# A change to a kernel

A Trainium2 kernel in raw Bass. Each change is traced through the code before it is run; then its result is given, and at the end why.

## The inputs

From the reference program:

~~~python
D_MODEL = 1024
BATCH = 1
SEQ = 256
DEPTH = 2
MEM_LEN = 256
EPS = 1e-6
CONV_A_WIDTH = D_MODEL // 2
CONV_A_KERNEL = 31
DIL_PATTERNS = ((128, 1), (512, 4), (2048, 16))
DIL_GROUPS = len(DIL_PATTERNS)
DIL_HEADS = 4
DIL_HEAD_DIM = 64
DIL_WIDTH = DIL_GROUPS * DIL_HEADS * DIL_HEAD_DIM
DIL_OUT = DIL_HEADS * DIL_HEAD_DIM
BLOCK = 128
SC_WIDTH = D_MODEL // 2
SC_KERNEL = 3
N_BRANCH = 3
OFF_A = 0
OFF_Q = OFF_A + 2 * CONV_A_WIDTH
OFF_K = OFF_Q + DIL_WIDTH
OFF_V = OFF_K + DIL_WIDTH
OFF_CB = OFF_V + DIL_WIDTH
OFF_CC = OFF_CB + SC_WIDTH
OFF_CH = OFF_CC + SC_WIDTH
OFF_G = OFF_CH + SC_WIDTH
N_IN = OFF_G + N_BRANCH * D_MODEL
XATTN_HEADS = 4
XATTN_HEAD_DIM = D_MODEL // XATTN_HEADS
D_FF = ((8 * D_MODEL // 3 + 255) // 256) * 256
N_EXPERTS = 8
TOP_K = 2
MOE_FF = 7 * D_MODEL // 2
N_DENSE = (DEPTH + 1) // 2
N_MOE = DEPTH // 2
kernel_name = "hybrid_conv_dilated_shortconv_moe_block"
_drawn_inputs = setup_inputs
def setup_inputs(seed: int = 0) -> dict:
    key = jax.random.key(seed)
    ks = iter(jax.random.split(key, 40))
    def nrm(shape, scale):
        return jax.random.normal(next(ks), shape, jnp.float32) * scale
    def gain(shape):
        return 1.0 + nrm(shape, 0.02)
    L = DEPTH
    return {
        "x": nrm((BATCH, SEQ, D_MODEL), 1.0),
        "mem": nrm((BATCH, MEM_LEN, D_MODEL), 1.0),
        "norm_mix_g": gain((L, D_MODEL)),
        "w_in": nrm((L, D_MODEL, N_IN), D_MODEL ** -0.5),
        "b_in": nrm((L, N_IN), 0.02),
        "a_conv_w": nrm((L, CONV_A_KERNEL, CONV_A_WIDTH), CONV_A_KERNEL ** -0.5),
        "a_conv_b": nrm((L, CONV_A_WIDTH), 0.02),
        "a_ln_g": gain((L, CONV_A_WIDTH)),
        "a_ln_b": nrm((L, CONV_A_WIDTH), 0.02),
        "a_w_out": nrm((L, CONV_A_WIDTH, D_MODEL), CONV_A_WIDTH ** -0.5),
        "b_w_out": nrm((L, DIL_OUT, D_MODEL), DIL_OUT ** -0.5),
        "c_conv_w": nrm((L, SC_KERNEL, SC_WIDTH), SC_KERNEL ** -0.5),
        "c_w_out": nrm((L, SC_WIDTH, D_MODEL), SC_WIDTH ** -0.5),
        "w_o": nrm((L, D_MODEL, D_MODEL), D_MODEL ** -0.5),
        "norm_x_g": gain((L, D_MODEL)),
        "norm_mem_g": gain((L, D_MODEL)),
        "xq_w": nrm((L, D_MODEL, D_MODEL), D_MODEL ** -0.5),
        "xk_w": nrm((L, D_MODEL, D_MODEL), D_MODEL ** -0.5),
        "xv_w": nrm((L, D_MODEL, D_MODEL), D_MODEL ** -0.5),
        "xo_w": nrm((L, D_MODEL, D_MODEL), D_MODEL ** -0.5),
        "norm_ffn_g": gain((L, D_MODEL)),
        "ffn_w1": nrm((N_DENSE, D_MODEL, D_FF), D_MODEL ** -0.5),
        "ffn_w3": nrm((N_DENSE, D_MODEL, D_FF), D_MODEL ** -0.5),
        "ffn_w2": nrm((N_DENSE, D_FF, D_MODEL), D_FF ** -0.5),
        "moe_router": nrm((N_MOE, D_MODEL, N_EXPERTS), D_MODEL ** -0.5),
        "moe_w1": nrm((N_MOE, N_EXPERTS, D_MODEL, MOE_FF), D_MODEL ** -0.5),
        "moe_w3": nrm((N_MOE, N_EXPERTS, D_MODEL, MOE_FF), D_MODEL ** -0.5),
        "moe_w2": nrm((N_MOE, N_EXPERTS, MOE_FF, D_MODEL), MOE_FF ** -0.5),
        "final_g": gain((D_MODEL,)),
    }
def setup_inputs(seed=0):
    import zlib
    import numpy as np
    out = dict(_drawn_inputs(seed))
    spreads = {}
    factors = {'a_ln_b': 2.807,
     'norm_x_g': 5.042,
     'norm_mem_g': 4.225,
     'final_g': 7.495,
     'norm_ffn_g': 3.41}
    for name, (base, spread) in spreads.items():
        noise = np.random.default_rng([zlib.crc32(name.encode()), seed]).standard_normal(out[name].shape)
        drawn = base * np.exp(spread * noise) if base else spread * noise
        out[name] = __import__('jax').numpy.asarray(drawn.astype(out[name].dtype))
    for name, factor in factors.items():
        out[name] = (out[name] * factor).astype(out[name].dtype)
    return out
~~~

## The kernel

This version passes the check below. Parts that the changes do not touch are left out, as marked.

~~~python
import concourse.bass as bass
from concourse import mybir
from contextlib import ExitStack
F32 = mybir.dt.float32
F32R = mybir.dt.float32r
BF16 = mybir.dt.bfloat16
U32 = mybir.dt.uint32
I32 = mybir.dt.int32
ALU = mybir.AluOpType
ACT = mybir.ActivationFunctionType
AX = mybir.AxisListType
P = 128
D = 1024
S = 256
DB = D // P
# ... lines 16 to 19 left out
AB = AW // P
# ... lines 21 to 28 left out
RAW, SPLIT = 6, 3
CW = 2048
NEG = -1e30
PLAN = [("agate", 0), ("aval", 0), ("agate", 1), ("aval", 1)]
# ... lines 33 to 38 left out
AT = {what: c for c, what in enumerate(PLAN)}
IN_BLOCK = {"aval": 0, "agate": 2, "q": 4, "k": 7, "v": 10, "cb": 13, "cc": 15, "ch": 17, "ga": 19, "gb": 23, "gc": 27}
C_FFN = len(PLAN)
HEAD_AT = [10, 13, 16, 19]
OT_AT = 23
CONV_C_AT = {17: (0, 1), 20: (2, 3)}
# ... lines 45 to 57 stand in the diff
UNSCALED = (0, 2, 3)
WIDE = ("q", "k", "cb", "cc", "ch", "gc", "gb", "ga", "wo", "xq", "xo")
GATES = [what for what in PLAN if what[0] in ("gc", "gb", "ga") and what != ("ga", 3)]
G_MIX, G_X, G_MEM, G_FFN, A_CB, A_LG, A_LB, C_CW = 0, 16, 32, 48, 64, 72, 80, 88
def trunk(nc, x_cols, mem_cols, columns, b_in, moe_router, final_g, stream, out):
    with ExitStack() as ctx:
        def sb(name, shape, dt=F32):
            return ctx.enter_context(nc.sbuf_tensor(name, shape, dt))
        def sem(name):
            return ctx.enter_context(nc.semaphore(name))
# ... lines 68 to 70 left out
        h_hl = sb("h_hl", [P, DB, 2, S], F32R)
        act_hl = sb("act_hl", [P, 4096], F32R)
        xT = sb("xT", [P, DB, S])
        memhat = sb("memhat", [P, DB, S])
        U = sb("U", [P, 14720])
        par = sb("par", [P, 4, P])
# ... lines 77 to 79 left out
        rstd = sb("rstd", [P, S])
# ... lines 81 to 83 left out
        bank = [psum[:, i, :] for i in range(8)]
# ... lines 85 to 100 left out
        sq, hf = u(0, DB, S), u(2048, DB, S)
        qT, kT = u(0, 6, S), u(1536, 6, S)
        vtok = u(3072, TB, GROUPS * HEADS * DH)
        apad = u(4608, AB, KA - 1 + S)
        aacc, agate = u(5752, AB, S), u(5752, AB, S)
# ... lines 106 to 124 left out
        sil, gf = u(4096, 2, 512), u(5120, 2, 512)
# ... lines 126 to 168 left out
        lo_ready = sem("lo_ready")
        w_used = sem("w_used")
# ... lines 171 to 177 left out
        x_ready = sem("x_ready")
# ... lines 179 to 181 left out
        ss_done = sem("ss_done")
        rt_ready = sem("rt_ready")
# ... lines 184 to 192 stand in the diff
        gated = sem("gated")
        pads = sem("pads")
# ... lines 195 to 228 left out
        def local(n):
            lay = int(n >= BASE[1])
            return lay, n - BASE[lay]
        def kind(n):
            return PLAN[local(n)[1]][0]
# ... lines 234 to 240 left out
        def x_at(q, pair):
            return (x_ready, 4 * q - 4 + pair + 1) if q else (in_x[pair], 16)
        def used_words(n):
# ... lines 244 to 255 stand in the diff
        def summed(n):
            return wide(n) and kind(n) not in ("wo", "xo")
# ... lines 258 to 262 left out
        def gate_at(lay, what):
            return len(GATES) * lay + GATES.index(what) + 1
# ... lines 265 to 271 stand in the diff
                return x_ready, 12 * lay + (0 if kind(n) == "wo" else 4) + PLAN[c][1] + 1
            dense = [BASE[i] + k for i in range(LAYERS) for k in range(C_FFN) if PLAN[k][0] not in ("wo", "xo")]
# ... lines 274 to 280 stand in the diff
            def load(at, src, wait=None, words=CW):
                if wait is not None:
                    sp.wait_ge(lo_ready, wait)
                sp.dma_start(raw[:, at, 0:words], src[:, 0:words]).then_inc(w_raw[at], 16)
            def dense(n):
                load(n % RAW, stream[n], n - RAW + 1 if n >= RAW else None, used_words(n))
            sp.dma_start(par[:, 3, :], columns[:, 3, :]).then_inc(in_gain, 16)
            for n in range(PARTED):
                for i in range(4):
                    words = slice(512 * i, 512 * i + 512)
                    sp.dma_start(raw[:, n, words], stream[n, :, words]).then_inc((in_part[n] + [w_raw[n]])[i], 16)
                if n == 1:
                    sp.dma_start(par[:, 0:3, :], columns[:, 0:3, :]).then_inc(in_par, 16)
            for lay in range(LAYERS):
                b = BASE[lay]
                for c, (what, i) in enumerate(PLAN):
                    n = b + c
                    if c == RAW:
                        if lay == 0:
                            sp.dma_start(memhat[:], mem_cols).then_inc(in_mem, 16)
                            sp.dma_start(router[:], moe_router[0].rearrange("(k p) e -> p k e", p=P)).then_inc(in_rt, 16)
                        else:
                            sp.wait_ge(hf_ready, 16)
                        sp.dma_start(vbias, b_in[lay:lay + 1, 2560:3328].to_broadcast([P, 768])).then_inc(in_vb, 16)
                    if n >= PARTED:
                        dense(n)
                if lay == 0:
                    f = b + C_FFN
                    dense(f)
                    dense(f + 1)
                    with sp.Fori(0, (FFB - 1) // 2) as i:
                        for c in range(6):
                            n0 = f + 2 + c
                            load(n0 % RAW, stream[bass.ds(6 * i + n0, 1)].rearrange("a p w -> p (a w)"), 6 * i + n0 - RAW + 1)
                    dense(f + 3 * FFB - 1)
            def experts(r):
                first = MOE + NE * PER_E * r
                def fetch(e, c):
                    if isinstance(e, int):
                        n = first + PER_E * e + c
                        dst, done, _ = landed(n)
                        if n < EXTRA:
                            sp.wait_ge(lo_ready, n - RAW + 1)
                        src = stream[MOE + PER_E * e + c]
# ... lines 325 to 442 left out
        def _(act):
# ... lines 444 to 448 left out
            def split(n):
                split_at(*landed(n), n, n - SPLIT + 1 if n >= SPLIT else None, used_words(n))
# ... lines 451 to 462 left out
            def raw_hi(q, pair):
# ... lines 464 to 468 left out
                ins.then_inc(xg_hi_s, 1)
            def norm_hi(q, pairs=range(4)):
                for pair in pairs:
                    act.wait_ge(hf_ready, 4 * q + pair + 1)
                    act.activation(h_hl[:, 2 * pair:2 * pair + 2, 0, :], hf[:, 2 * pair:2 * pair + 2, :],
                                   ACT.Copy).then_inc(h_hi_s, 1)
            for i in range(4):
                act.dma_start(xT[:, 2 * i:2 * i + 2, :], x_cols[:, 2 * i:2 * i + 2, :]).then_inc(in_x[i], 16)
# ... lines 477 to 488 left out
            for i in range(4):
# ... lines 490 to 495 stand in the diff
                return par[:, 0, 62 * lay + cblock:62 * lay + cblock + 1]
# ... lines 497 to 509 left out
            def post(n):
                lay, c = local(n)
                b = BASE[lay]
                what, i = PLAN[c]
# ... lines 514 to 520 stand in the diff
                        act.wait_ge(pads, 2 * (lay + 1))
                    if what == "ga":
                        act.wait_ge(gated, 8 * lay + i + 1)
                    first, to = halves(n)[0], whole(lay, what, i)
                    if what == "xq":
                        act.activation(to, first, ACT.Copy).then_inc(half_s, 1)
                    else:
                        for k in range(2):
                            ins = act.activation(to[:, k, :], first[:, k, :], ACT.Identity, bias=bias(lay, 2 * blk + k))
                        ins.then_inc(half_s, 1)
                elif (what, i) == ("ga", 3):
                    act.wait_ge(gated, 8 * lay + i + 1)
                    src = bank[2 * (n % 2)]
                    for k in range(2):
                        ins = act.activation(gates[:, 2 * i + k, :], src[:, 256 * k:256 * k + 256], ACT.Sigmoid,
                                             bias=bias(lay, 2 * blk + k))
# ... lines 537 to 591 left out
                if c == AT["xo", 0] and lay:
# ... lines 593 to 613 stand in the diff
                    what, i = PLAN[c]
                    s_, val = taken(n)
                    act.wait_ge(s_, val)
                    act.activation(whole(lay, what, i), whole(lay, what, i), ACT.Sigmoid).then_inc(sig, 1)
# ... lines 618 to 622 left out
                if n == 6:
                    act.wait_ge(mss_done, 1)
                    s_, val = taken(3)
                    act.wait_ge(s_, val)
                    act.activation(rstd[:], bank[7][:, 0:256], ACT.Sqrt, bias=small[:, 32:33]).then_inc(mrt_ready, 1)
# ... lines 628 to 633 left out
                if c == LN_AT[1]:
                    act.wait_ge(ln_st, 2 * lay + 2)
                    act.activation(rstd[:], bank[LN_BANK[1]][:, 0:256], ACT.Sqrt, scale=float(D) / AW,
                                   bias=small[:, 32:33]).then_inc(ln_rt, 1)
                if c == LN_AT[1] + 1:
                    act.wait_ge(ln_y, lay + 1)
                    for k in range(AB):
                        ins = act.activation(asq[:, k, :], aacc[:, k, :], ACT.Silu,
                                             scale=par[:, 3, A_LG + 4 * lay + k:A_LG + 4 * lay + k + 1],
                                             bias=par[:, 3, A_LB + 4 * lay + k:A_LB + 4 * lay + k + 1])
# ... lines 644 to 646 left out
                if c == MEM_AT[0]:
                    for half in range(2):
                        act.wait_ge(mf_ready, 2 * lay + half + 1)
                        act.activation(m_early[:, 4 * half:4 * half + 4, :], hf[:, 4 * half:4 * half + 4, :],
                                       ACT.Copy).then_inc(m_early_s, 1)
# ... lines 652 to 667 stand in the diff
                    for k in range(3):
# ... lines 669 to 672 left out
                    def steps(i, first):
                        for c in range(6):
                            n0 = f + 2 + c
                            if c == 1 and not first:
                                ffn_half(sil[:, 0, :], 0, 6 * i + f, gate_half)
# ... lines 678 to 692 stand in the diff
                    split(f + 3 * FFB - 1)
                    ffn_half(sil[:, 0, :], 0, f + 3 * FFB - 3, gate_half)
# ... lines 695 to 700 left out
                    for i in range(4):
# ... lines 702 to 707 stand in the diff
                        post(n)
                        split(n + SPLIT)
            act.wait_ge(ss_done, 6)
            act.activation(root_t, bank[6][:, 0:2], ACT.Sqrt, bias=small[:, 32:33]).then_inc(rt_ready, 1)
# ... lines 712 to 830 left out
        def _(dve):
# ... lines 832 to 837 left out
            def split_at(src, n, value, words=CW):
                dve.wait_ge(hi_ready, value)
                dve.tensor_tensor(wlo[:, n % SPLIT, 0:words], src[:, 0:words],
                                  whi[:, n % SPLIT, 0:words].bitcast(F32), ALU.subtract).then_inc(lo_ready, 1)
            def split(n):
                split_at(landed(n)[0], n, n + 1, used_words(n))
            def raw_lo(q, pair):
                dve.wait_ge(xg_hi_s, 4 * UNSCALED.index(q) + pair + 1)
                for c in (2 * pair, 2 * pair + 1):
                    ins = dve.scalar_tensor_tensor(xg_lo[:, c, :], xT[:, c, :], par[:, 3, gain(q) + c:gain(q) + c + 1],
                                                   xg_hi[:, c, :].bitcast(F32), op0=ALU.mult, op1=ALU.subtract)
                ins.then_inc(xg_lo_s, 1)
# ... lines 850 to 869 stand in the diff
            settled()
# ... lines 871 to 878 left out
            def split_part(n, i):
                dve.wait_ge(*((hi_ready, n + 1) if i == 3 else (part_hi, 3 * n + i + 1)))
                words = slice(512 * i, 512 * i + 512)
                dve.tensor_tensor(wlo[:, n, words], raw[:, n, words], whi[:, n, words].bitcast(F32), ALU.subtract)\
                   .then_inc(lo_ready if i == 3 else part_lo, 1)
# ... lines 884 to 886 left out
                split_part(0, i)
# ... lines 888 to 893 stand in the diff
                xb = xT[:, 2 * pair:2 * pair + 2, :]
                if wide(n):
                    first, second = halves(n)
                    mine(dve.tensor_tensor(xb, first, xb, ALU.add))
                    settled()
                    dve.tensor_tensor(xb, second, xb, ALU.add).then_inc(x_ready, 1)
                else:
                    dve.tensor_tensor(xb, bank[2 * (n % 2)][:].rearrange("p (a b) -> p a b", a=2), xb, ALU.add)\
                       .then_inc(x_ready, 1)
            taps = [0, 0]
            def conv_a_ops(lay, count):
                for _ in range(count):
                    k, c = divmod(taps[0] - KA * AB * lay, AB)
                    w = par[:, 1 + lay, 4 * k + c:4 * k + c + 1]
                    src = apad[:, c, k:k + S]
# ... lines 909 to 951 left out
            def gate_out(n, k):
                what, i = PLAN[local(n)[1]]
                to = (merged if what == "cout" else gates)[:, 4 * i + 2 * k:4 * i + 2 * k + 2, :]
                return dve.tensor_tensor(to, bank[2 * (n % 2) + k][:].rearrange("p (a b) -> p a b", a=2), to, ALU.mult)
            def add_out(pair):
                to = merged[:, 2 * pair:2 * pair + 2, :]
                dve.tensor_tensor(to, gates[:, 2 * pair:2 * pair + 2, :], to, ALU.add).then_inc(gated, 1)
            def post(n):
# ... lines 960 to 962 left out
                src = narrow(n)
                if c == LN_AT[1] + 2:
# ... lines 965 to 973 stand in the diff
                    dve.tensor_tensor(apad[:, 2 * i:2 * i + 2, KA - 1:], src[:].rearrange("p (a b) -> p a b", a=2),
# ... lines 975 to 981 stand in the diff
                        mine(dve.scalar_tensor_tensor(dst, dst, par[:, 0, col:col + 1], agate[:, 2 * i + k, :],
                                                      op0=ALU.add, op1=ALU.mult))
                elif summed(n):
                    to = whole(lay, what, i)
                    dve.wait_ge(half_s, half_at(n))
                    dve.tensor_tensor(to, halves(n)[1], to, ALU.add).then_inc(out_dve, 1)
                    if what == "ch":
                        s_, val = taken(n)
                        dve.wait_ge(s_, val)
# ... lines 991 to 1076 left out
                if c == LN_AT[1] + 1:
# ... lines 1078 to 1080 left out
                    dve.tensor_tensor(aacc, aacc, rstd[:].unsqueeze(1).to_broadcast([P, AB, S]), ALU.mult).then_inc(ln_y, 1)
                if c in MEM_AT[1:]:
                    half = MEM_AT.index(c) - 1
                    dve.wait_ge(m_early_s, 2 * lay + half + 1)
                    dve.tensor_tensor(m_lo[:, 4 * half:4 * half + 4, :], hf[:, 4 * half:4 * half + 4, :],
                                      m_early[:, 4 * half:4 * half + 4, :].bitcast(F32), ALU.subtract).then_inc(m_lo_s, 1)
                if c == AT["ga", 3]:
                    for pair in range(4):
                        pr = slice(2 * pair, 2 * pair + 2)
                        dve.wait_ge(mg_hi_s, 4 * lay + pair + 1)
                        dve.tensor_tensor(h_hl[:, pr, 1, :], merged[:, pr, :], h_hl[:, pr, 0, :].bitcast(F32), ALU.subtract)\
                           .then_inc(mg_lo_s, 1)
# ... lines 1093 to 1101 stand in the diff
                        mine(dve.tensor_reduce(small[:, 24 + 2 * i:26 + 2 * i],
                                               bank[4 + i][:].rearrange("p (a b) -> p a b", a=2), AX.X, ALU.max))
# ... lines 1104 to 1114 left out
                if c == AT["xv", 3]:
                    for i in range(4):
                        dve.wait_ge(xo_hi_s, 4 * lay + i + 1)
                        dve.tensor_tensor(h_hl[:, 2 * i:2 * i + 2, 1, :], bank[4 + i][:].rearrange("p (a b) -> p a b", a=2),
# ... lines 1119 to 1146 stand in the diff
                dve.wait_ge(silu_s, i + 1)
                dve.tensor_tensor(gf[:, j, :], gf[:, j, :], sil[:, j, :], ALU.mult).then_inc(g_s, 1)
                dve.wait_ge(g_hi_s, i + 1)
# ... lines 1150 to 1162 stand in the diff
                    for k in range(3):
                        post(f - 3 + k)
                        if k < 2:
                            split(f + k)
                    def steps(i, first):
                        for c in range(6):
                            n0 = f + 2 + c
                            if c == 1:
                                ffn_gate(2 * i, 0, f + 1, first)
# ... lines 1172 to 1182 stand in the diff
                    split(f + 3 * FFB - 1)
                    ffn_gate(FFB - 1, 0)
                    ffn_dve(FFB - 1, 0)
# ... lines 1186 to 1192 stand in the diff
                        dve.tensor_tensor(xb, bank[4 + i][:].rearrange("p (a b) -> p a b", a=2), xb, ALU.add)\
                           .then_inc(x_ready, 1)
                        if i:
                            raw_lo(3, i - 1)
# ... lines 1197 to 1202 stand in the diff
                        post(n)
                        if n < MOE - 1:
# ... lines 1205 to 1376 left out
        def _(pe):
            def three(o, st, mv, start, stop, **kw):
                pe.matmul(o, st[0], mv[0], start=start, stop=False, **kw)
                pe.matmul(o, st[0], mv[1], start=False, stop=False, **kw)
                return pe.matmul(o, st[1], mv[0], start=False, stop=stop, **kw)
            def wt(n, k, cols, at, width):
                return tuple(w[:, n % SPLIT, k * cols + at:k * cols + at + width] for w in (whi, wlo))
            def parts(hi, lo, k):
                return hi[:, k, :], lo[:, k, :]
# ... lines 1386 to 1388 left out
            h_parts, xg_parts = (h_hl[:, :, 0, :], h_hl[:, :, 1, :]), (xg_hi, xg_lo)
            h_hi, h_lo = h_parts
# ... lines 1391 to 1397 stand in the diff
                free(n)
                for o in range(2):
                    if o and midway:
                        midway()
                    for k in range(DB):
                        if parts_ready and o == 0 and k % 2 == 0:
                            pe.wait_ge(parts_ready[0], parts_ready[1] + k // 2 + 1)
                        if wide(n):
                            ins = both(bank[2 * (n % 2) + o], wt(n, k, 256, 128 * o, 128), h_hl[:, k, :, :],
                                       k == 0, k == DB - 1)
                        else:
                            ins = three(narrow(n)[:, 256 * o:256 * o + 256], wt(n, k, 256, 128 * o, 128),
                                        parts(*of, k), k == 0, k == DB - 1)
                ins.then_inc(w_used, 1)
            def opening_in(n, q, to, midway=None):
                if n >= PARTED:
                    pe.wait_ge(lo_ready, n + 1)
                for ks in ((0, 1), (2, 3), (4, 5), (6, 7)):
                    part = ks[0] // 2
                    if n < PARTED:
                        pe.wait_ge(*((lo_ready, n + 1) if part == 3 else (part_lo, 3 * n + part + 1)))
                    pe.wait_ge(xg_lo_s, 4 * UNSCALED.index(q) + part + 1)
                    for o in range(2):
                        if o and ks[-1] == DB - 1 and midway:
                            midway()
                        for k in ks:
                            ins = three(to[:, 256 * o:256 * o + 256], wt(n, k, 256, 128 * o, 128), parts(*xg_parts, k),
                                        k == 0 and o == 0, k == DB - 1, skip_group_check=True)
                ins.then_inc(w_used, 1)
# ... lines 1427 to 1468 left out
            def norm(q):
                for pair in range(4):
                    norm_pair(q, pair)
# ... lines 1472 to 1474 left out
            def scores(lay, h):
# ... lines 1476 to 1481 stand in the diff
                    pe.matmul(bank[4][:, P * g:P * g + P], q_[:, 0:P], k_[:, 0:P], start=True, stop=True)
# ... lines 1483 to 1494 left out
            def weigh(lay, h):
                k = 4 * lay + h
                pe.wait_ge(pT_ready, k + 1)
                if h == 0:
                    s_, val = taken(BASE[lay] + AT["v", 2])
                    pe.wait_ge(s_, val)
# ... lines 1501 to 1509 left out
            def route_pair(pair):
                if pair == 0:
                    pe.wait_ge(in_rt, 16)
                pe.wait_ge(hf_ready, 20 + pair + 1)
# ... lines 1514 to 1526 left out
            for lay in range(LAYERS):
# ... lines 1528 to 1533 stand in the diff
                    for h in range(HEADS):
# ... lines 1535 to 1604 left out
                    elif what == "bout":
# ... lines 1606 to 1615 stand in the diff
                    elif (what, i) == ("wo", 0):
# ... lines 1617 to 1623 left out
                    else:
# ... lines 1625 to 1637 stand in the diff
                    def down(n0, value, steps, j, last=False):
                        pe.wait_ge(lo_ready, value)
                        pe.wait_ge(g_lo_s, steps)
                        for o in range(DB):
                            for k in range(2):
                                hid = tuple(a[j][:, 256 * k:256 * k + 256] for a in (g_hi, g_lo))
                                ins = three(bank[4 + o // 2][:, 256 * (o % 2):256 * (o % 2) + 256],
# ... lines 1645 to 1659 stand in the diff
                        pe.wait_ge(up_raw, 1)
                        for o in range(4):
                            pe.matmul(bank[4 + o][:], zeros[:, 0:P], zeros, start=True, stop=False, skip_group_check=True)
# ... lines 1663 to 1673 stand in the diff
                        steps(i, False)
# ... lines 1675 to 1748 left out
                def up(c, e, o):
                    n0 = first + c
                    half = c % 2
                    pe.wait_ge(lo_ready, PER_E * e + n0 + 1)
                    for k in range(4):
                        tok = tuple(a[:, P * (4 * half + k):P * (4 * half + k) + P] for a in (he_hi, he_lo))
                        ins = three(o, tok, wt(n0, k, 512, 0, 512), half == 0 and k == 0, half == 1 and k == 3)
                    ins.then_inc(w_used, 1)
# ... lines 1757 to 1881 left out
    for lay in range(LAYERS):
# ... lines 1883 to 1885 left out
        for c, (what, i) in enumerate(PLAN):
# ... lines 1887 to 1926 left out
    for lay in range(LAYERS):
# ... lines 1928 to 1952 left out
~~~

## The check

Each version is built for the chip and then run in the instruction-level simulator with its race detector on. The run must end, and the outputs must be finite and agree with the reference within bounds. A version can fail by a data race, a semaphore race, a deadlock, NaN or inf, wrong values, a read of memory that it has not written, or a refusal by the build. The simulator fills memory that was never written with NaN and refuses most reads of bytes that still belong to an earlier tile. The race detector takes semaphore waits and drains, with what follows from them, as order. Queue order serves between TensorE's matmuls and transposes, except in the row-tile case below; on another engine it does not order a compute instruction's write after an earlier compute instruction's read, whatever the distance. It also counts as data races, when nothing orders them, two engines on one PSUM bank and 32-partition quadrant, reads included; two matmuls from different row tiles of one tiling mode into one bank and quadrant; and two Pool instructions in which different Q7 cores both read or both write the same 16 partitions, the cores being counted from each operand's start partition. A wait on an engine's compute instruction covers its earlier compute instructions. Most reads of SBUF or PSUM bytes last written under another tensor's name are refused, padding included.

## Change 1, to the kernel above

~~~diff
--- before.py
+++ after.py
@@ -45,13 +45,14 @@
 C_AT = 21
 LN_AT = (29, 30)
 MEM_AT = (32, 33, 35)
-CONV_A_AT = dict(zip(range(3, 28), (6, 6, 6, 4, 6, 6, 6, 3, 4, 6, 4, 6, 9, 3, 0, 6, 5, 0, 5, 6, 3, 6, 6, 6, 6)))
+CONV_A_AT = dict(zip(range(3, 28), (2, 6, 6, 4, 7, 7, 7, 3, 4, 6, 4, 6, 9, 3, 0, 6, 5, 0, 5, 6, 3, 6, 6, 6, 7)))
 BASE = [0, 57 + 3 * FFB]
 WT_BANK, FINAL_BANK = (0, 1, 4, 5), (2, 3, 7, 0)
 ROW_ORDER, ROW_BANK, XT_BANK = (0, 2, 1, 3), (2, 4, 5, 1), (0, 7, 7, 7)
 MOE = BASE[1] + 57
 PER_E = 6 * FSTEPS
 PARTED = 3
+RAW_CHUNKS, RAW_BANK = 6, (0, 2, 1, 3, 0, 2)
 EXTRAS = 3
 EXTRA = MOE + NE * PER_E - EXTRAS
 SUMMED = (0, 1, 2, 3, 4)
@@ -184,9 +185,9 @@
         hf_ready = sem("hf_ready")
         h_hi_s = sem("h_hi_s")
         h_lo_s = sem("h_lo_s")
-        xg_hi_s, xg_lo_s, a_sig, sig, half_s, gate_half, up_half, gate_raw, up_raw, ff_done = (
-            sem(s_) for s_ in ("xg_hi_s", "xg_lo_s", "a_sig", "sig", "half_s", "gate_half", "up_half", "gate_raw", "up_raw",
-                               "ff_done"))
+        xg_hi_s, xg_lo_s, raw_end, sig, half_s, gate_half, up_half, gate_raw, up_raw, ff_part = (
+            sem(s_) for s_ in ("xg_hi_s", "xg_lo_s", "raw_end", "sig", "half_s", "gate_half", "up_half", "gate_raw", "up_raw",
+                               "ff_part"))
         mf_ready, m_early_s, m_hi_s, m_lo_s = sem("mf_ready"), sem("m_early_s"), sem("m_hi_s"), sem("m_lo_s")
         out_act = sem("out_act")
         out_dve = sem("out_dve")
@@ -244,12 +245,12 @@
             return 1024 if local(n)[1] < len(PLAN) and kind(n) == "bout" else CW
         def unscaled(n):
             lay, c = local(n)
-            return 3 * lay in UNSCALED and c < 4
+            return 3 * lay in UNSCALED and c < RAW_CHUNKS
         def wide(n):
             what = PLAN[local(n)[1]]
-            return what[0] in WIDE and what not in (("ga", 3), ("xo", 2), ("xo", 3))
+            return what[0] in WIDE and not unscaled(n) and what not in (("ga", 3), ("xo", 2), ("xo", 3))
         def narrow(n):
-            return bank[(0, 2, 1, 3)[local(n)[1]] if unscaled(n) else 2 * (n % 2)]
+            return bank[RAW_BANK[local(n)[1]] if unscaled(n) else 2 * (n % 2)]
         def halves(n):
             two = psum[:, 2 * (n % 2):2 * (n % 2) + 2, :]
             return two[:, :, 0:256], two[:, :, 256:512]
@@ -265,7 +266,7 @@
         def gain(q):
             return (G_MIX, G_X, G_FFN)[q % 3] + 8 * (q // 3)
         def by_vector(n):
-            return wide(n) or kind(n) in ("agate", "aval", "v", "cout", "bout", "aout")
+            return wide(n) or unscaled(n) or kind(n) in ("v", "cout", "bout", "aout")
         def taken(n):
             lay, c = local(n)
             if kind(n) in ("wo", "xo"):
@@ -274,7 +275,7 @@
             mine = by_vector(n)
             return (out_dve if mine else out_act), sum(1 for m in dense if m <= n and by_vector(m) == mine)
         def norm_bank(q):
-            return bank[3 if q == 3 else 7]
+            return bank[7]
         LN_BANK = (5, 6)
         @block.sync
         def _(sp):
@@ -490,6 +491,7 @@
                 squares(0, i)
             for i in range(4):
                 split_part(2, i)
+            split(3)
             root(0)
             act.wait_ge(in_par, 16)
             def bias(lay, cblock):
@@ -514,7 +516,7 @@
                 act.wait_ge(w_used, n + 1)
                 if what in IN_BLOCK:
                     blk = IN_BLOCK[what] + i
-                if what == "agate" and unscaled(n):
+                if unscaled(n):
                     pass
                 elif summed(n):
                     if what == "ch":
@@ -593,21 +595,21 @@
                     before_root()
                 if c == AT["xo", 3] and lay == 0:
                     before_root()
+                    split(b + C_FFN + 2)
                     root(2)
-                    split(b + C_FFN + 2)
-                    norm_hi(2)
             def after_split(n):
                 lay, c = local(n)
-                if unscaled(n) and PLAN[c][0] == "agate":
-                    i = PLAN[c][1]
+                if unscaled(n) and PLAN[c][0] in ("agate", "q"):
+                    what, i = PLAN[c]
                     s_, val = taken(n)
                     act.wait_ge(s_, val)
                     for k in range(2):
-                        to = agate[:, 2 * i + k, :]
-                        ins = act.activation(to, to, ACT.Sigmoid, bias=bias(lay, 2 * (IN_BLOCK["agate"] + i) + k))
-                    ins.then_inc(a_sig, 1)
-                if unscaled(n) and c < 2:
-                    norm_hi(3 * lay, (2 * c, 2 * c + 1))
+                        to = (agate if what == "agate" else qT)[:, 2 * i + k, :]
+                        ins = act.activation(to, to, ACT.Sigmoid if what == "agate" else ACT.Identity,
+                                             bias=bias(lay, 2 * (IN_BLOCK[what] + i) + k))
+                    ins.then_inc(raw_end, 1)
+                if unscaled(n) and c < 4:
+                    norm_hi(3 * lay, (c,))
                 if PLAN[c][0] == "xo" and lay == 0 and PLAN[c][1] < 3:
                     squares(2, PLAN[c][1])
                 if wide(n) and PLAN[c] in GATES:
@@ -652,16 +654,19 @@
             def ffn_half(to, at, used, done):
                 act.wait_ge(w_used, used)
                 act.activation(to.rearrange("p (a b) -> p a b", a=2), psum[:, at:at + 2, 0:256], ACT.Copy).then_inc(done, 1)
-            def ffn_act(i, j):
+            def ffn_act(i, j, first=False):
                 act.wait_ge(gate_raw, i + 1)
                 act.activation(sil[:, j, :], sil[:, j, :], ACT.Silu).then_inc(silu_s, 1)
                 act.wait_ge(g_s, i + 1)
+                if first:
+                    act.wait_ge(ff_part, 1)
                 act.activation(g_hi[j], gf[:, j, :], ACT.Copy).then_inc(g_hi_s, 1)
             for lay in range(LAYERS):
                 b = BASE[lay]
                 for n in range(b + SPLIT, b + C_FFN):
                     post(n - SPLIT)
-                    split(n)
+                    if n > b + SPLIT:
+                        split(n)
                     after_split(n - SPLIT)
                 if lay == 0:
                     f = b + C_FFN
@@ -678,15 +683,18 @@
                             if c == 2:
                                 if not first:
                                     ffn_half(gf[:, 0, :], 2, 6 * i + f + 1, up_half)
-                                ffn_act(2 * i, 0)
-                            if c == 4:
+                                ffn_act(2 * i, 0, first)
+                            if c == 4 and not first:
                                 ffn_half(sil[:, 1, :], 0, 6 * i + f + 3, gate_half)
                             if c == 5:
-                                ffn_half(gf[:, 1, :], 2, 6 * i + f + 4, up_half)
+                                if not first:
+                                    ffn_half(gf[:, 1, :], 2, 6 * i + f + 4, up_half)
                                 ffn_act(2 * i + 1, 1)
                             if c or not first:
                                 split_at(raw[:, n0 % RAW, :], w_raw[n0 % RAW], 16 * i + 16 * (n0 // RAW + 1), n0,
                                          6 * i + n0 - SPLIT + 1)
+                            if first and c < 4:
+                                norm_hi(2, (c,))
                     steps(0, True)
                     with act.Fori(1, (FFB - 1) // 2) as i:
                         steps(i, False)
@@ -702,6 +710,7 @@
                         squares(3, i)
                     before_root()
                     split(BASE[1] + 2)
+                    split(BASE[1] + 3)
                     root(3)
                 else:
                     for n in range(MOE - SPLIT, MOE):
@@ -850,20 +859,29 @@
             def reciprocal_root(q):
                 dve.wait_ge(rt_ready, q + 1)
                 mine(dve.reciprocal(rstd[:], rstd[:]))
-            def normalise(q, parts, pairs=range(4)):
+            def scaled(q, pair):
                 settled()
-                pairs = list(pairs)
-                for pair in pairs + [pairs[-1] + 1]:
-                    if pair in pairs:
-                        for c in (2 * pair, 2 * pair + 1):
-                            ins = dve.scalar_tensor_tensor(hf[:, c, :], xT[:, c, :], par[:, 3, gain(q) + c:gain(q) + c + 1],
-                                                           rstd[:], op0=ALU.mult, op1=ALU.mult)
-                        ins.then_inc(hf_ready, 1)
-                    if pair > pairs[0] and parts:
-                        dve.wait_ge(h_hi_s, 4 * q + pair)
-                        pr = slice(2 * pair - 2, 2 * pair)
-                        dve.tensor_tensor(h_hl[:, pr, 1, :], hf[:, pr, :], h_hl[:, pr, 0, :].bitcast(F32), ALU.subtract)\
-                           .then_inc(h_lo_s, 1)
+                for c in (2 * pair, 2 * pair + 1):
+                    ins = dve.scalar_tensor_tensor(hf[:, c, :], xT[:, c, :], par[:, 3, gain(q) + c:gain(q) + c + 1],
+                                                   rstd[:], op0=ALU.mult, op1=ALU.mult)
+                ins.then_inc(hf_ready, 1)
+            def scaled_lo(q, pair):
+                dve.wait_ge(h_hi_s, 4 * q + pair + 1)
+                pr = slice(2 * pair, 2 * pair + 2)
+                dve.tensor_tensor(h_hl[:, pr, 1, :], hf[:, pr, :], h_hl[:, pr, 0, :].bitcast(F32), ALU.subtract)\
+                   .then_inc(h_lo_s, 1)
+            def normalise(q, pairs):
+                for pair in pairs:
+                    scaled(q, pair)
+                    if pair > pairs[0]:
+                        scaled_lo(q, pair - 1)
+                scaled_lo(q, pairs[-1])
+            def one_pair(q, c):
+                scaled(q, c)
+                if c:
+                    scaled_lo(q, c - 1)
+                if c == 3:
+                    scaled_lo(q, 3)
             dve.wait_ge(const, 5)
             mine(dve.tensor_scalar(ban[:, 0, :], dist, 0.0, NEG, ALU.is_lt, ALU.mult))
             mine(dve.tensor_scalar(ban[:, 1, :], dist, float(P), NEG, ALU.is_gt, ALU.mult))
@@ -888,6 +906,7 @@
             for n in range(1, PARTED):
                 for i in range(4):
                     split_part(n, i)
+            split(3)
             reciprocal_root(0)
             dve.wait_ge(in_par, 16)
             def residual(n, lay, pair):
@@ -965,9 +984,10 @@
                     dve.wait_ge(a_hi_s, lay + 1)
                     dve.tensor_tensor(a_lo, asq, a_hi.bitcast(F32), ALU.subtract).then_inc(a_lo_s, 1)
                 dve.wait_ge(w_used, n + 1)
-                if what == "agate" and unscaled(n):
+                if unscaled(n) and what != "aval":
                     settled()
-                    dve.tensor_tensor(agate[:, 2 * i:2 * i + 2, :], src[:].rearrange("p (a b) -> p a b", a=2),
+                    dve.tensor_tensor((agate if what == "agate" else qT)[:, 2 * i:2 * i + 2, :],
+                                      src[:].rearrange("p (a b) -> p a b", a=2),
                                       rstd[:].unsqueeze(1).to_broadcast([P, 2, S]), ALU.mult).then_inc(out_dve, 1)
                 elif what == "aval":
                     dve.wait_ge(pads, 2 * (lay + 1))
@@ -975,7 +995,7 @@
                                       rstd[:].unsqueeze(1).to_broadcast([P, 2, S]), ALU.mult).then_inc(out_dve, 1)
                     s_, val = taken(n)
                     dve.wait_ge(s_, val)
-                    dve.wait_ge(a_sig, 2 * lay + i + 1)
+                    dve.wait_ge(raw_end, 4 * lay + i + 1)
                     for k in range(2):
                         dst = apad[:, 2 * i + k, KA - 1:]
                         col = 62 * lay + 2 * (IN_BLOCK[what] + i) + k
@@ -1093,9 +1113,9 @@
                 if c == AT["wo", 3] + 1:
                     dve.wait_ge(m_lo_s, 2 * lay + 2)
                     reciprocal_root(3 * lay + 1)
-                    normalise(3 * lay + 1, True, (0, 1))
+                    normalise(3 * lay + 1, (0, 1))
                 if c == AT["wo", 3] + 2:
-                    normalise(3 * lay + 1, True, (2, 3))
+                    normalise(3 * lay + 1, (2, 3))
                 if c == AT["xv", 0]:
                     for i in range(4):
                         dve.wait_ge(xs_done, 4 * lay + i + 1)
@@ -1119,28 +1139,26 @@
                                           h_hl[:, 2 * i:2 * i + 2, 0, :].bitcast(F32), ALU.subtract).then_inc(xo_lo_s, 1)
                 if c == AT["xo", 3] and lay == 0:
                     raw_lo(2, 3)
+                    split(b + C_FFN + 2)
                     reciprocal_root(2)
-                    normalise(2, True, (0, 1))
-                    split(b + C_FFN + 2)
-                    normalise(2, True, (2, 3))
             def ffn_gate(i, j, used=None, first=False):
                 to = sil[:, j, :].rearrange("p (a b) -> p a b", a=2)
                 if first:
                     dve.wait_ge(w_used, used)
-                    ins = dve.tensor_tensor(to, bank[4][:].rearrange("p (a b) -> p a b", a=2),
+                    ins = dve.tensor_tensor(to, bank[0 if j else 4][:].rearrange("p (a b) -> p a b", a=2),
                                             rstd[:].unsqueeze(1).to_broadcast([P, 2, S]), ALU.mult)
                 else:
-                    dve.wait_ge(gate_half, i)
+                    dve.wait_ge(gate_half, i - 1)
                     ins = dve.tensor_tensor(to, psum[:, 0:2, 256:512], to, ALU.add)
                 ins.then_inc(gate_raw, 1)
             def ffn_dve(i, j, used=None, first=False):
                 to = gf[:, j, :].rearrange("p (a b) -> p a b", a=2)
                 if first:
                     dve.wait_ge(w_used, used)
-                    ins = dve.tensor_tensor(to, bank[5][:].rearrange("p (a b) -> p a b", a=2),
+                    ins = dve.tensor_tensor(to, bank[2 if j else 5][:].rearrange("p (a b) -> p a b", a=2),
                                             rstd[:].unsqueeze(1).to_broadcast([P, 2, S]), ALU.mult)
                 else:
-                    dve.wait_ge(up_half, i)
+                    dve.wait_ge(up_half, i - 1)
                     ins = dve.tensor_tensor(to, psum[:, 2:4, 256:512], to, ALU.add)
                 ins.then_inc(up_raw, 1)
                 dve.wait_ge(up_raw, i + 1)
@@ -1150,13 +1168,14 @@
                 dve.tensor_tensor(g_lo[j], gf[:, j, :], g_hi[j].bitcast(F32), ALU.subtract).then_inc(g_lo_s, 1)
             def after_split(n):
                 lay, c = local(n)
-                if unscaled(n) and c < 2:
-                    normalise(3 * lay, True, (2 * c, 2 * c + 1))
+                if unscaled(n) and c < 4:
+                    one_pair(3 * lay, c)
             for lay in range(LAYERS):
                 b = BASE[lay]
                 for n in range(b + SPLIT, b + C_FFN):
                     post(n - SPLIT)
-                    split(n)
+                    if n > b + SPLIT:
+                        split(n)
                     after_split(n - SPLIT)
                 if lay == 0:
                     f = b + C_FFN
@@ -1172,11 +1191,13 @@
                             if c == 2:
                                 ffn_dve(2 * i, 0, f + 2, first)
                             if c == 4:
-                                ffn_gate(2 * i + 1, 1)
+                                ffn_gate(2 * i + 1, 1, f + 3, first)
                             if c == 5:
-                                ffn_dve(2 * i + 1, 1)
+                                ffn_dve(2 * i + 1, 1, f + 4, first)
                             if c or not first:
                                 split_at(raw[:, n0 % RAW, :], n0, 6 * i + n0 + 1)
+                            if first and c < 4:
+                                one_pair(2, c)
                     steps(0, True)
                     with dve.Fori(1, (FFB - 1) // 2) as i:
                         steps(i, False)
@@ -1186,7 +1207,7 @@
                     split(BASE[1])
                     for i in range(4):
                         if i < 3:
-                            dve.wait_ge(ff_done, i + 1)
+                            dve.wait_ge(ff_part, i + 2)
                         else:
                             dve.wait_ge(w_used, BASE[1])
                         xb = xT[:, 2 * i:2 * i + 2, :]
@@ -1197,6 +1218,7 @@
                     raw_lo(3, 3)
                     split(BASE[1] + 1)
                     split(BASE[1] + 2)
+                    split(BASE[1] + 3)
                     reciprocal_root(3)
                 else:
                     for n in range(MOE - SPLIT, MOE):
@@ -1391,7 +1413,7 @@
             def free(n):
                 lay, c = local(n)
                 if c >= 4:
-                    s_, val = taken(n - 2)
+                    s_, val = taken(n - 4 if unscaled(n) else n - 2)
                     pe.wait_ge(s_, val)
             def chunk_in(n, parts_ready=None, midway=None, of=h_parts):
                 pe.wait_ge(lo_ready, n + 1)
@@ -1476,6 +1498,7 @@
                 if h == 0:
                     s_, val = taken(BASE[lay] + AT["k", 2])
                     pe.wait_ge(s_, val)
+                    pe.wait_ge(raw_end, 4 * lay + 4)
                 for g in range(GROUPS):
                     c, p0 = 2 * g + h // 2, 64 * (h % 2)
                     q_, k_ = qT[p0:p0 + 64, c, :], kT[p0:p0 + 64, c, :]
@@ -1528,6 +1551,8 @@
                 b = BASE[lay]
                 for c, (what, i) in enumerate(PLAN):
                     n = b + c
+                    if c == 2:
+                        norm(3 * lay)
                     if n == 7:
                         pe.wait_ge(msq_sum, 4)
                         stat(msq[:, 0:DB:2, :], DB // 2).then_inc(mss_done, 1)
@@ -1606,10 +1631,10 @@
                         pe.wait_ge(o_lo_s, lay + 1)
                         chunk_out(n, o_hi, o_lo, 2, mean_sum if c == LN_AT[0] + 1 else None)
                     elif c == 0 or n < PARTED:
-                        opening_in(n, 3 * lay, narrow(n), (lambda: norm(3 * lay)) if c == 1 else None)
+                        opening_in(n, 3 * lay, narrow(n))
                     elif unscaled(n):
-                        chunk_in(n, midway=(lambda: norm(3 * lay)) if c == 1 else None, of=xg_parts)
-                    elif c == 4:
+                        chunk_in(n, of=xg_parts)
+                    elif c == RAW_CHUNKS:
                         chunk_in(n, (h_lo_s, 12 * lay))
                     elif c == LN_AT[1] + 1:
                         chunk_in(n, midway=square_sum)
@@ -1625,13 +1650,23 @@
                         chunk_in(n)
                 if lay == 0:
                     f = b + C_FFN
+                    def raw_up(n0, bk, last=False):
+                        pe.wait_ge(lo_ready, n0 + 1)
+                        for j, pair in enumerate((3, 0, 1, 2) if last else range(4)):
+                            for o in range(2):
+                                for k in (2 * pair, 2 * pair + 1):
+                                    ins = three(bank[bk][:, 256 * o:256 * o + 256], wt(n0, k, 256, 128 * o, 128),
+                                                parts(*xg_parts, k), j == o == k % 2 == 0, j == 3 and k % 2 == 1,
+                                                skip_group_check=True)
+                            if last and j == 0:
+                                ins.then_inc(ff_part, 1)
+                        ins.then_inc(w_used, 1)
                     def up(n0, value, bk, evicted, count, first=False):
                         pe.wait_ge(lo_ready, value)
-                        if not first:
-                            pe.wait_ge(evicted, count)
+                        pe.wait_ge(evicted, count)
                         for o in range(2):
                             for k in range(DB):
-                                if first and bk == 0 and o == 0 and k % 2 == 0:
+                                if first and o == 0 and k % 2 == 0:
                                     pe.wait_ge(h_lo_s, 8 + k // 2 + 1)
                                 ins = both(bank[bk + o], wt(n0, k, 256, 128 * o, 128), h_hl[:, k, :, :], k == 0, k == DB - 1)
                         ins.then_inc(w_used, 1)
@@ -1645,15 +1680,10 @@
                                             wt(n0, k, D, P * o, P), hid, False, False,
                                             skip_group_check=True)
                             if last and o % 2 and o < DB - 1:
-                                ins.then_inc(ff_done, 1)
+                                ins.then_inc(ff_part, 1)
                         ins.then_inc(w_used, 1)
                     opening_in(f, 2, bank[4], lambda: norm(2))
-                    pe.wait_ge(lo_ready, f + 2)
-                    for o in range(2):
-                        for k in range(DB):
-                            ins = three(bank[5][:, 256 * o:256 * o + 256], wt(f + 1, k, 256, 128 * o, 128),
-                                        parts(*xg_parts, k), k == 0, k == DB - 1)
-                    ins.then_inc(w_used, 1)
+                    raw_up(f + 1, 5)
                     def clear():
                         pe.wait_ge(z_ready, 1)
                         pe.wait_ge(gate_raw, 1)
@@ -1663,11 +1693,13 @@
                     def steps(i, first):
                         for j in (1, 2):
                             c = 3 * (j - 1)
-                            opening = first and j == 1
-                            up(f + 2 + c, 6 * i + f + 3 + c, 0, gate_raw, 2 * i + j, opening)
-                            up(f + 3 + c, 6 * i + f + 4 + c, 2, up_raw, 2 * i + j, opening)
-                            if opening:
+                            if first and j == 1:
+                                raw_up(f + 2, 0)
+                                raw_up(f + 3, 2, True)
                                 clear()
+                            else:
+                                up(f + 2 + c, 6 * i + f + 3 + c, 0, gate_raw, 2 * i + j, first)
+                                up(f + 3 + c, 6 * i + f + 4 + c, 2, up_raw, 2 * i + j)
                             down(f + 4 + c, 6 * i + f + 5 + c, 2 * i + j, (j - 1) % 2)
                     steps(0, True)
                     with pe.Fori(1, (FFB - 1) // 2) as i:
~~~

### Trace

1. Hunks in order.
- `CONV_A_AT` counts; new `RAW_CHUNKS = 6`, `RAW_BANK = (0, 2, 1, 3, 0, 2)`.
- Semaphores: `a_sig` becomes `raw_end`, `ff_done` becomes `ff_part`.
- `unscaled` covers c < 6; `wide`, `narrow` and `by_vector` follow it. `norm_bank` is always bank 7.
- Act: early `split(3)`; unscaled posts pass; `after_split` handles agate and q and does one pair of `norm_hi` per chunk for c < 4; `ffn_act` waits on `ff_part`; the first FFN steps skip the halves and do `norm_hi(2, (c,))`; early `split(BASE[1] + 3)`.
- Vector: `normalise` is split into `scaled`, `scaled_lo` and `one_pair`; early `split(3)`; q evictions times `rstd`; `raw_end` waits; `one_pair` in `after_split` for c < 4; the FFN's second block comes from banks 0 and 2; residual counts shift; early `split(BASE[1] + 3)`.
- PE: `free` looks back 4 for unscaled chunks; `scores` waits on `raw_end`; `norm` sits before chunk 2; `h_lo_s` waits move to c = 6; `raw_up`; rewritten first FFN steps.

2. Convolution counts. Old: 22 + 21 + 20 + 18 + 16 + 27 = 124. New: (2+6+6+4) = 18, (7+7+7+3) = 24, then 20, 18, 16, (3+6+6+6+7) = 28, also 124 = 31 * 4. The total holds. The body of `conv_a_ops` is mostly left out, so its inner waits cannot be read.

3. Banks of the raw chunks. Chunk 4 writes bank 0 after `taken(0)`, chunk 5 bank 2 after `taken(1)`. Chunk 6 (wide) writes banks 0 and 1 after `taken(4)`; `out_dve` is cumulative, so chunk 2's read of bank 1 is covered. Chunk 7 writes banks 2 and 3 after `taken(5)`, which covers chunk 3. FFB = 2816 / 256 = 11, so `BASE[1]` = 57 + 33 = 90, even, and the parity is the same in layer 1. Closed by `s_, val = taken(n - 4 if unscaled(n) else n - 2)`.

4. Is `rstd` overwritten while q still needs it? At n == 6 Act writes `rstd` after `taken(3)`, but Vector now reads it for chunks 4 and 5. Act's `after_split(5)` comes earlier on Act's own queue and executes `act.wait_ge(s_, val)` for `taken(5)`, which covers Vector's multiply for q1. Closed by that wait.

5. `raw_end`. Each layer gives agate 0, agate 1, q 0, q 1: four increments, all by Act. `aval` waits for `4 * lay + i + 1`, which is 1 and 2, then 5 and 6. `scores` waits for `4 * lay + 4`. This orders Act's bias writes to `qT` before PE reads them.

6. Layer 0 start. PE runs chunks 0 and 1, giving `w_used` 2, then `norm(0)`. Act's `split(3)` needs `w_used` 1 and precedes `root(0)`, so no cycle arises. Vector's `split(3)` needs `hi_ready` 4. In iteration n = 3 neither engine splits and `after_split(0)` does pair 0; n = 4 does `split(4)` then pair 1; n = 5 does `split(5)` then pair 2; n = 6 does `split(6)` then pair 3. In layer 0 the sync queue at c == 6 loads `memhat` and the router without waiting on `hf_ready`. Layer 0 advances; PE's chunk 6 waits for `h_lo_s` 1 to 4, which arrive after `split(6)`.

7. The move to bank 7 for q = 3. The FFN residual for pair 3 is read from bank 7 by Vector. `norm(3)` follows opening chunk 90, which waits for `xg_lo_s` through part 3; Vector issues `raw_lo(3, 3)` after the residual read. That wait covers the read, so no bank conflict follows.

8. First FFN block pair. `raw_up(f + 2, 0)` and `raw_up(f + 3, 2, True)` are evicted by Vector from banks 0 and 2 after `w_used` f+3 and f+4. The first `up`, for f + 5, waits for `gate_raw` 2, and the following one for `up_raw` 2, so both banks are free. `gate_half` now starts with block 2, and `dve.wait_ge(gate_half, i - 1)` asks for 1 there. `ff_part` is 1 after pair 3 of f + 3, then 2, 3 and 4 from the last `down`; the residual waits are `i + 2` = 2, 3, 4. Pair c of q = 2 is normalised at c = 0 to 3, ahead of the PE waits `h_lo_s` 9 to 12. Whether `g_hi[0]` lies on the xg parts is in left-out lines; the `ff_part` wait orders it after the pair 3 reads.

9. Layer 1, the same schedule against the sync queue. The unchanged loading code says, at `if c == RAW:` with RAW = 6 and lay = 1:
`sp.wait_ge(hf_ready, 16)`
then the `vbias` DMA, and only then `dense(n)` for n = 96. Which instruction brings `hf_ready` to 16? Each normalisation adds four, and `norm_hi` waits for `4 * q + pair + 1`; q = 3, pair = 3 gives 16. The router's wait `20 + pair + 1` for q = 5 confirms the numbering. So 16 is the increment in `scaled(3, 3)`.

10. Where is `scaled(3, 3)` on Vector? `one_pair(3 * lay, c)` with c = 3 runs in `after_split(93)`. The loop is
`post(n - SPLIT)`, `if n > b + SPLIT: split(n)`, `after_split(n - SPLIT)`.
With n - 3 = 93, n = 96. Vector therefore executes `post(93)`, `split(96)`, `after_split(93)`. Trips by hand:
- n = 93: `post(90)`, no split, pair 0, `hf_ready` 13.
- n = 94: `post(91)`, `split(94)`, pair 1, `hf_ready` 14.
- n = 95: `post(92)`, `split(95)`, pair 2, `hf_ready` 15.
- n = 96: `post(93)`, `split(96)` must pass before pair 3 can give 16.

11. What does `split(96)` need? Vector waits `dve.wait_ge(hi_ready, value)` with value 97. That is Act's split of chunk 96, which waits through `landed(96)` for the chunk's raw words. The body of `landed` is left out, but `dense(n)` puts chunk 96 in `raw[:, 96 % 6]` with an increment of `w_raw[0]`, and the printed FFN split uses the count `16 * (n0 // RAW + 1)`, each chunk's own load. The sync queue issues that load only after `hf_ready` 16.
The cycle: sync waits for Vector's pair 3; Vector waits for Act's high part of chunk 96; Act waits for sync's load of chunk 96. Could a later or other instruction supply the sixteenth count? Act's `norm_hi` only waits on `hf_ready`, and the memory norm uses `mf_ready`. Nothing printed does.

12. Did the earlier version have this cycle? There `after_split(91)` did pairs 2 and 3 in iteration n = 94, after `split(94)`. Chunk 94's load is issued at c = 4, ahead of the wait at c == 6, so 16 arrived two iterations before `split(96)`. Spreading the pairs over c < 4 moved the increment past the split that depends on it. The early `split(93)` does not help: it removes only the split in iteration 93.

13. Weighing. The bank, `rstd` and FFN questions close on printed waits, apart from aliases and inner waits in left-out lines. The three-way wait in layer 1 holds on every schedule, because each link is program order on one queue or a semaphore wait. The forecast is a hang at chunk 96, with sync stuck at `hf_ready` 16 while the count is 15.

Verdict before the run: it deadlocks (chance of passing: 4 in 100).

### Result

The version deadlocked.

~~~text
DeadlockException: Deadlock detected!
simulate(): machine quiescent with 22 timeline(s) still parked — deadlock:
  core 0 I-10091: parked on SemWait { wait: SyncWait { sync_type: semaphore, id: 110, ant_name: Some("lo_ready"), wait_mode: sem_ge_imm, wait_value: Some(97), wait_reg: None }, receive_overhead_ns: 12 }
  core 0 I-1400: parked on SemWait { wait: SyncWait { sync_type: semaphore, id: 138, ant_name: Some("sq_ready"), wait_mode: sem_ge_imm, wait_value: Some(17), wait_reg: None }, receive_overhead_ns: 35 }
  core 0 I-2205: parked on SemWait { wait: SyncWait { sync_type: semaphore, id: 100, ant_name: Some("w_raw0"), wait_mode: sem_ge_imm, wait_value: Some(272), wait_reg: None }, receive_overhead_ns: 4 }
[cut]
~~~

## Trying a fix

Steps 9 to 12 found this fault. `w_raw0` at 272 = 16 * 17 is Act's wait for chunk 96; `lo_ready` 97 is likely PE's for that chunk. The message is cut before sync's `hf_ready` 16. The repair must issue load 96 ahead of that wait.

~~~diff
--- before.py
+++ after.py
@@ -297,5 +297,5 @@
                 for c, (what, i) in enumerate(PLAN):
                     n = b + c
-                    if c == RAW:
+                    if c == RAW + lay:
                         if lay == 0:
                             sp.dma_start(memhat[:], mem_cols).then_inc(in_mem, 16)
~~~

In layer 1 `dense(96)` is now issued at c = 6, needing only `lo_ready` 91. Both halves of split 96 can finish, Vector reaches pair 3, and `hf_ready` 16 releases the `vbias` load at c = 7, still guarded by the same count. Layer 0 is unchanged. Load 97 waits behind it, but pair 3 does not need chunk 97. The remaining risk is a later layer 1 fault that the hang hid, such as an alias in left-out lines. Chance of passing: 85 in 100.

The patched version passed the check.

The run confirms that loading chunk 96 before the `hf_ready` 16 wait ends the hang, and that the changed convolution and FFN schedule passes; the patched version was not run on a chip. It cures the fault. It keeps all of the change; only the layer 1 `vbias` load moves behind load 96. "The repair must issue load 96 ahead of that wait" is too strong: `one_pair(3, 3)` ahead of Vector's `split(96)` would also break the cycle.

## Why change 1 failed

The rule comes from the code: a semaphore wait whose increment lies behind that same wait never ends. The earlier kernel kept it, because count 16 came in `after_split(91)`, after `split(94)`, and chunk 94's load is issued at c = 4, ahead of sync's wait at c == 6.

A chip would very likely hang too (not run). The cycle is made of real semaphore waits, and the Trainium skill's "Debugging Trainium Hangs" lists unsatisfiable waits as a cause.

The trace in hindsight. Steps 9 to 11 decided the case, and they hold. The printed messages show Act's wait for load 96 but not sync's wait on `hf_ready`, which is read from the code and borne out by the patch. Step 6 is wrong in a detail that does not matter to the verdict: of `h_lo_s` 1 to 4 only 3 and 4 arrive after `split(6)`, while `one_pair` gives 1 in iteration n = 4 and 2 in n = 5. Recounting agrees: both convolution tables sum to 124, `BASE[1]` is 90, and the q = 3 pairs give 13 to 16. Step 11 inferred the body of `landed` from printed neighbours, and the parked `w_raw0` wait bears that out. Step 2's inner convolution waits and step 8's alias doubt rested on left-out lines. The patched version keeps those lines and passes, which closes both doubts for this check.

To carry over. When a producer's increments are moved later in its program, list every wait on that semaphore, including unchanged ones on the loading queue. For each, check that nothing which must finish before the needed increment depends on anything that the waiting queue issues after its wait.
